# A change to a kernel

A Trainium2 kernel in raw Bass. Each change is traced through the code before it is run; then its result is given, and at the end why.

## The inputs

From the reference program:

~~~python
D_MODEL = 1024
BATCH = 1
SEQ = 256
DEPTH = 1
GDN_HEADS = 8
GDN_HEAD_DIM = 128
GDN_WIDTH = GDN_HEADS * GDN_HEAD_DIM
SSD_HEADS = 16
SSD_HEAD_DIM = 64
SSD_WIDTH = SSD_HEADS * SSD_HEAD_DIM
SSD_GROUPS = 2
SSD_STATE = 128
BC_WIDTH = SSD_GROUPS * SSD_STATE
MIX_WIDTH = GDN_WIDTH + SSD_WIDTH
CONV_K = 7
CHUNK = 64
N_EXPERTS = 16
EXPERT_FF = 512
EC_FACTOR = 2
EPS = 1e-6
DT_MIN = 1e-3
DT_MAX = 0.1
CONV_CH = 3 * GDN_WIDTH + SSD_WIDTH + 2 * BC_WIDTH
GATE_CH = GDN_WIDTH + SSD_WIDTH
SCALAR_CH = 4 * GDN_HEADS + 2 * SSD_HEADS
PROJ_OUT = CONV_CH + GATE_CH + SCALAR_CH
F32 = jnp.float32
DEPTH_2 = 2
BLOCK = 128
NEG = -1e30
MLA_HEADS = 8
MLA_Q_RANK = 256
MLA_KV_RANK = 128
MLA_NOPE = 64
MLA_ROPE = 32
MLA_V = 64
MLA_WIDTH = MLA_HEADS * MLA_V
ROPE_THETA = 10000.0
SWA_HEADS = 8
SWA_KV_HEADS = 2
SWA_GROUP = SWA_HEADS // SWA_KV_HEADS
SWA_HEAD_DIM = 64
SWA_WINDOW = 128
SWA_WIDTH = SWA_HEADS * SWA_HEAD_DIM
SWA_KV_WIDTH = SWA_KV_HEADS * SWA_HEAD_DIM
N_BRANCH = 3
def setup_inputs(seed=0):
    out = dict(first_inputs(seed))
    for name, value in second_inputs(seed + 1).items():
        if name != "x":
            out[name + "_2"] = value
    return out
def setup_inputs(seed=0):
    import zlib
    import numpy as np
    out = dict(_drawn_inputs(seed))
    spreads = {}
    factors = {'conv_b': 3.408,
     'gdn_norm_w': 4.728,
     'ssd_D': 5.606,
     'ssd_norm_w': 3.967,
     'norm2_w': 3.921,
     'b_ada_2': 2.773,
     'g_q_2': 8.0,
     'g_kv_2': 3.103,
     'sink_2': 28.578,
     'lam_k1_2': 8.0,
     'lam_k2_2': 19.842,
     'lam_q2_2': 2.817,
     'g_sub_2': 3.165}
    for name, (base, spread) in spreads.items():
        noise = np.random.default_rng([zlib.crc32(name.encode()), seed]).standard_normal(out[name].shape)
        drawn = base * np.exp(spread * noise) if base else spread * noise
        out[name] = __import__('jax').numpy.asarray(drawn.astype(out[name].dtype))
    for name, factor in factors.items():
        out[name] = (out[name] * factor).astype(out[name].dtype)
    return out
~~~

## The kernel

This version passes the check below. Parts that the changes do not touch are left out, as marked.

~~~python
import math
from contextlib import ExitStack
import concourse.bass as bass
from concourse import mybir
import numpy as np
P = 128
F32 = mybir.dt.float32
F32R = mybir.dt.float32r
ALU = mybir.AluOpType
ACT = mybir.ActivationFunctionType
AX_X = mybir.AxisListType.X
EPS = 1e-6
T = 256
TT = T // P
D = 1024
DK = D // P
GH, GD = 8, 128
# ... lines 18 to 20 left out
CONV_CH = 3 * GH * GD + SH * SP_ + 2 * SG * P
CT = CONV_CH // P
GATE_CH = GH * GD + SH * SP_
# ... lines 24 to 30 left out
NE, CAP, FF = 16, 32, 512
# ... lines 32 to 46 left out
BLK = 4096
RING = 5
COLW = 512
HI = 2048
COPIES = 16
IN_BIAS, IN_GATES, IN_MIXED, IN_TOKENS = RING, RING + 1, RING + 2, RING + 3
FIRST_PLACES = (3, 2, IN_BIAS, IN_GATES, 1, 0, RING - 1, IN_MIXED, IN_TOKENS)
NEXT_PLACES = FIRST_PLACES[:-1]
# ... lines 55 to 64 left out
MODS = 3 * DK
# ... lines 66 to 69 left out
        self.sem, self.names, self.n = sem, names.split(), 0
    def at(self, name, r=0):
        return r * len(self.names) + self.names.index(name) + 1
    def one(self, name):
        due = self.names[self.n % len(self.names)]
        assert due == name, (due, name)
        self.n += 1
        return 1
# ... lines 78 to 86 left out
def constants_mixer():
# ... lines 88 to 90 left out
    parts = [eye, np.ones((P, P)), col >= row, col <= row,
# ... lines 92 to 119 left out
def stream_plan():
    plan = [("w_in", 0, 0, DK, n * COLW, COLW) for n in range((CONV_CH + GATE_CH) // COLW)]
# ... lines 122 to 146 left out
def hybrid_kernel(nc, A, out, scratch):
    plan = stream_plan()
    parts_of = [(n, i, -(-k * w // HI)) for n, (name, _, _, k, _, w) in enumerate(plan) if name in SPLIT
                for i in range(-(-k * w // HI))]
    n1, n2 = (next(n for n, block in enumerate(plan) if block[0] == name) for name in ("w_gate", "w_in_2"))
    slot = [n % 2 if n < n1 else FIRST_PLACES[n - n1] if n < n1 + len(FIRST_PLACES) else NEXT_PLACES[(n - n1 - len(FIRST_PLACES)) % len(NEXT_PLACES)]
            if n < n2 else LAYER_SLOTS[(n - n2) % (RING - 1)] for n in range(len(plan))]
    ctx = ExitStack()
    with ctx:
        def sem(name):
            return ctx.enter_context(nc.semaphore(name))
# ... lines 158 to 163 left out
        bank = [ctx.enter_context(nc.psum_tensor(f"bank{i}", [P, 512], F32)) for i in range(8)]
        ring, ring_r = zip(*[twin(f"ring{i}", BLK) for i in range(RING - 1)])
# ... lines 166 to 183 left out
        n2_rows = sb("n2_rows", DK)
# ... lines 185 to 259 left out
        with ExitStack() as st:
            xn2, xn2_r = twin("xn2", TT, D, where=st)
            with ExitStack() as s2:
                xn2_hi = s2.enter_context(nc.sbuf_tensor("xn2_hi", [P, TT, D], F32R))
# ... lines 264 to 272 left out
            sel = w_hi_r[0][:, 0:TT * NE * CAP].rearrange("p (t n) -> p t n", t=TT)
# ... lines 274 to 276 left out
            xsT = sb("xsT", DK, NE * CAP, where=st)
# ... lines 278 to 281 left out
            halves = {IN_MIXED: (place_half[:], w_hi[1][:]),
# ... lines 283 to 286 left out
            lam = picks.rearrange("p a (l n) -> p (a l n)", l=L2).rearrange("p (a l n) -> p a l n", a=4, l=L2)
            lsum = sb("lsum", 2, L2, where=st)
# ... lines 289 to 332 left out
        landed = [sem(f"landed{i}") for i in range(IN_TOKENS + 1)]
# ... lines 334 to 344 left out
        def parts(block):
            name, i, k0, nk, c0, n = block
            if isinstance(i, tuple):
                return [A[name][0, e].rearrange("(p k) n -> p (k n)", p=P)[:, k0 * n:(k0 + nk) * n] for e in i]
            return [A[name][i].rearrange("(k p) n -> p k n", p=P)[:, k0:k0 + nk, c0:c0 + n]]
# ... lines 350 to 358 left out
        for h, (n, i, m) in enumerate(parts_of):
            name, l, _, _, c0, w = plan[n]
# ... lines 361 to 369 left out
        def part_views(h):
            n, i, m = parts_of[h]
            nk, w = plan[n][3], plan[n][5]
# ... lines 373 to 378 left out
        front_act = Steps(sem("front_act"), "rms n0 n1 n2 n3 n4 n5 n6 n7 beta lnd eg ed")
        front_dve = Steps(sem("front_dve"), "cols xn0 xn1 g gc halves rows done")
# ... lines 381 to 397 left out
        NAT = [(vnat, VT0, t, q) for t in range(TT) for q in range(2)] \
# ... lines 399 to 406 left out
        gdn_pe = [Steps(sem(f"gdn_pe{s}"), "P5 X5 Y5 P6 Y6 u S K2 Q2 u2 o") for s in range(2)]
# ... lines 408 to 411 left out
        ssd_y_pe = Steps(sem("ssd_y_pe"), "y")
# ... lines 413 to 425 left out
        mix_gdn, mix_ssd = Steps(sem("mix_gdn"), "pair"), Steps(sem("mix_ssd"), "mixed")
        delta_norm, token_norm = sem("delta_norm"), sem("token_norm")
        mix_sums = Steps(sem("mix_sums"), "ssd")
        mixT_pe = Steps(sem("mixT_pe"), "bank")
# ... lines 430 to 434 left out
        n_out = next(n for n, block in enumerate(plan) if block[0] == "w_out")
        def wo_piece(q):
            n, at = n_out + q // 4, q % 4 * HI // 2
            return [v[slot[n]][:, at:at + HI // 2].rearrange("p (k n) -> p k n", k=2) for v in (ring, ring_r)] + [wo_home[q % 4]]
# ... lines 439 to 444 left out
        pre_act = Steps(sem("pre_act"), "lam")
        pre_dve = Steps(sem("pre_dve"), "table lam mod g0 g1 g2 g3 f0 f1")
        table_out = sem("table_out")
        rt_act = Steps(sem("rt_act"), "n0 n1 n2 squares exp hi0 hi1")
# ... lines 449 to 451 left out
        gat_pe = Steps(sem("gat_pe"), "k")
        gat_act = Steps(sem("gat_act"), "k")
        sw_pe = Steps(sem("sw_pe"), "bank")
        sw_dve = Steps(sem("sw_dve"), "bank")
# ... lines 456 to 462 left out
        ln_act = Steps(sem("ln_act"), "n0 n1 n2 n3")
# ... lines 464 to 485 left out
        def proj_jobs(b):
# ... lines 487 to 489 left out
            if b == 0:
                return [[("nat", 0, 512, t, [(cqkv[:, t, :], 0, 416, ACT.Copy, 1.0), (zb[:, t, 0:96], 416, 512, ACT.Silu, 1.0)]),
                         ("nat", 0, 416, t, [(zb[:, t, 96:512], 0, 416, ACT.Silu, 1.0)])] for t in range(TT)]
            if b == 1:
                return [[("T", i * 256, 256, None, [(flat(qbT[:, 2 * i:2 * i + 2, :]), 0, 512, ACT.Copy, DS ** -0.5)])
                         for i in range(2)],
                        [("T", 0, 128, None, [(kbT[:, 0, :], 0, 256, ACT.Copy, 1.0)]),
                         ("both", 0, 256, None, [(vb[:, t, :], 256 * t + 128, 256 * t + 256, ACT.Copy, 1.0) for t in range(TT)])],
                        [("nat", 0, 512, t, [(zb[:, t, :], 0, 512, ACT.Silu, 1.0)]) for t in range(TT)]]
            return [[("T", i * 256, 256, None, [(flat(dst[:, 2 * i:2 * i + 2, :]), 0, 512, ACT.Copy, s)]) for i in range(2)]
                    for dst, s in ((qcT, DD ** -0.5), (kcT, 1.0))] + \
                   [[("nat", 0, 512, t, [(vc[:, t, :], 0, 512, ACT.Copy, 1.0)]) for t in range(TT)]]
# ... lines 502 to 521 left out
            return cols[:, c:c + 1]
        block = ctx.enter_context(nc.Block())
        @block.sync
        def _(sp):
            sp.dma_start(xres[:], A["x"][0].rearrange("(t p) d -> p t d", p=P)).then_inc(load_x, 16)
            sp.dma_start(eye[:], A["tri"][:, 0, :]).then_inc(load_eye, 16)
            for i, (name, at, lo, n) in enumerate(ROW_LOADS):
                sp.dma_start(rows[at % P:at % P + n, at // P, :], A[name + "_rows"][lo:lo + n, :]).then_inc(load_rows, 16)
            sp.dma_start(wscal[:], A["w_in"][0].rearrange("(k p) n -> p k n", p=P)[:, :, PROJ - SCAL:PROJ]
                         ).then_inc(load_small, 16)
            for dst, name in ((brow, "dtb"), (arow, "alog"), (drow, "ssd_D")):
                lo = 0
                for part in (A[name] if isinstance(A[name], list) else [A[name]]):
# ... lines 535 to 549 stand in the diff
                    sp.wait_ge(table_out, 16)
                    for q in range(P // COPIES):
# ... lines 552 to 565 stand in the diff
                    for i in range(2):
                        sp.dma_start(w_r[:, :, i * NE:(i + 1) * NE], A["w_router"][0].rearrange("(k p) e -> p k e", p=P)
                                     ).then_inc(load_router, 16)
                    for src, at, n_rows in LATE_ROW_LOADS:
                        sp.dma_start(rows[at - V_GPOST:at - V_GPOST + n_rows, 4, :], src).then_inc(load_late_rows, 16)
                    sp.dma_start(slots[:], A["slots"]).then_inc(load_router, 16)
                    sp.dma_start(n2_rows[:], A["norm2_w"][0].rearrange("(p k) -> p k", p=P)).then_inc(load_router, 16)
            sp.wait_ge(cmb_dve.sem, cmb_dve.at("done1"))
            for i in range(4):
                t, half = i // 2, i % 2
                sp.wait_ge(x_done, i + 1)
                sp.dma_start(out[0, t * P:(t + 1) * P, half * COLW:(half + 1) * COLW], xres[:, t, half * COLW:(half + 1) * COLW]
                             ).then_inc(stored, 16)
            sp.wait_ge(stored, 4 * 16)
        @block.tensor
        def _(pe):
            taken = [0]
            def take(name):
                n = taken[0]
                taken[0] += 1
                got, i, _, nk, _, w = plan[n]
                assert got == name, (got, name)
                pe.wait_ge(landed[slot[n]], arrived(n))
                if not isinstance(i, tuple):
                    return ring[slot[n]][:, 0:nk * w].rearrange("p (k n) -> p k n", k=nk)
                halves_ = halves.get(slot[n]) or [ring[slot[n]][:, j * nk * w:(j + 1) * nk * w] for j in range(2)]
                return [v.rearrange("p (k n) -> p k n", k=nk) for v in halves_]
# ... lines 593 to 598 left out
            def take_split(name):
                n = taken[0]
                taken[0] += 1
                assert plan[n][0] == name and parts_of[part[0]][:2] == (n, 0), (plan[n], name)
                return parts_of[part[0]][2]
            def next_part():
# ... lines 605 to 607 left out
                _, lo, hi = part_views(h)
# ... lines 609 to 613 left out
            def mm(o, lhsT, rhs, start=True, stop=True):
                return release(nc.tensor.matmul(o, lhsT, rhs, start=start, stop=stop))
# ... lines 616 to 623 left out
            for i, n in enumerate(ROWS_IN):
# ... lines 625 to 659 left out
            for n in range(CONV_CH // COLW):
# ... lines 661 to 668 left out
                if n == 1:
                    pe.wait_ge(load_tri, 16)
                    pe.wait_ge(front_dve.sem, front_dve.at("g"))
                    for i, m in enumerate(("fw", "bw", "ones")):
                        last = mm(bank[5][:, i * 96:(i + 1) * 96], TRI[m], g[:].rearrange("p c n -> p (c n)"))
                    last.then_inc(front_pe.sem, front_pe.one("cs"))
                if n == 3:
                    pe.wait_ge(front_dve.sem, front_dve.at("halves"))
# ... lines 677 to 722 left out
            def nat_bank(i):
                dst, t0, t, q = NAT[i]
# ... lines 725 to 791 left out
            for r in range(GH // 2):
# ... lines 793 to 859 left out
                for s in range(2):
                    h = 2 * r + s
                    p_, d_, a_ = gdn_pe[s], gdn_dve[s], gdn_act[s]
                    pe.wait_ge(d_.sem, d_.at("r", r))
                    for i, (c, d) in enumerate(SECOND):
# ... lines 865 to 868 left out
                for s in range(2):
                    h = 2 * r + s
                    p_, d_, a_ = gdn_pe[s], gdn_dve[s], gdn_act[s]
                    pe.wait_ge(a_.sem, a_.at("u", r))
                    pe.wait_ge(d_.sem, d_.at("u2", r))
                    for c, (f, w_) in enumerate(((0, 3), (2, 1))):
# ... lines 875 to 885 left out
            def mix_transposes(i, b):
# ... lines 887 to 890 left out
                if i == 4:
                    pe.wait_ge(mix_ssd.sem, 1)
# ... lines 893 to 899 left out
                last.then_inc(mixT_pe.sem, 1)
            for u in range(8):
# ... lines 902 to 926 left out
                last.then_inc(ssd_y_pe.sem, ssd_y_pe.one("y"))
# ... lines 928 to 945 left out
            for k8 in range(2):
                for half in range(2):
                    take("w_out")
                    for j in range(4):
# ... lines 950 to 963 left out
                        _, w_lo, w_high = wo_piece(q)
                        for t in range(TT):
                            if q == 0 and t == 1:
                                pe.wait_ge(ssdy_dve.sem, 4)
                            for k in range(2):
                                m = DK * k8 + 2 * j + k
                                tokens = slice(t * P, (t + 1) * P)
# ... lines 971 to 978 left out
            pe.wait_ge(load_router, 64)
            pe.wait_ge(rt_act.sem, rt_act.at("n1"))
            logit_sums(0)
            logit_sums(1).then_inc(rt_pe.sem, rt_pe.one("sums"))
            pe.wait_ge(rt_dve.sem, rt_dve.at("sums"))
            for t in range(TT):
                last = mm(bank[4][:, t * NE:(t + 1) * NE], work[:, t * P:(t + 1) * P], same)
            last.then_inc(rt_pe.sem, rt_pe.one("logits"))
            pe.wait_ge(rt_dve.sem, rt_dve.at("aff"))
            for t in range(TT):
                last = tr(bank[5][0:NE, t * P:(t + 1) * P], aff[:, t, :])
            last.then_inc(rt_pe.sem, rt_pe.one("affT"))
            pe.wait_ge(rt_dve.sem, rt_dve.at("mask"))
# ... lines 992 to 1012 stand in the diff
                    for j in range(4):
                        gi, t = 2 * i + j // 2, j % 2
                        last = tr(q4(bank[6 + i], j), selw[:, t, gi * P:(gi + 1) * P])
                    last.then_inc(sw_pe.sem, 1)
            def norm_rows():
                pe.wait_ge(pre_dve.sem, pre_dve.at("mod"))
                pe.wait_ge(sw_dve.sem, 2)
                for i in range(6):
                    if i >= 2:
                        pe.wait_ge(pre_dve.sem, pre_dve.at(f"g{i - 2}"))
                    for j in range(4):
                        l, k = i // 2, 4 * (i % 2) + j
                        col = modc[:, l * MODS + 2 * DK + k:l * MODS + 2 * DK + k + 1] if l < L2 else cols[:, V_FN + k:V_FN + k + 1]
# ... lines 1026 to 1032 left out
            def combine_next():
                if combined[0] == (0, 0):
                    pe.wait_ge(pre_dve.sem, pre_dve.at("f1"))
# ... lines 1036 to 1039 left out
            for gi in range(NE // EG):
                if gi:
                    pe.wait_ge(ex_dve.sem, ex_dve.at("h", gi - 1))
                for pair in range(2):
                    for i_block, (name, k0) in enumerate(pair_order(gi * EG + 2 * pair)):
                        o = ("w_gate", "w_up").index(name)
                        w = take(name)
                        for k in range(DK // 2):
                            if gi == pair == 0 and i_block in (0, 2):
                                pe.wait_ge(gat_act.sem, k0 + k + 1)
                            for i in range(2):
                                j = 2 * pair + i
                                e = gi * EG + j
                                last = mm(bank[o][j * CAP:(j + 1) * CAP, :], xsT[:, k0 + k, e * CAP:(e + 1) * CAP],
# ... lines 1054 to 1066 stand in the diff
                for j in range(4):
                    last = tr(q4(bank[2], j), hid[:, gi % 2, j::FF // P])
                last.then_inc(ex_pe.sem, ex_pe.one("hT"))
                pe.wait_ge(ex_act.sem, ex_act.at("hT", gi))
                if gi:
                    pe.wait_ge(ex_dve.sem, ex_dve.at("y0", gi - 1))
                    pe.wait_ge(ex_act.sem, ex_act.at("y1", gi - 1))
                for pair in range(2):
                    for k0 in range(0, FF // P, 2):
                        w = take("w_down")
                        for half in range(2):
                            for k in range(2):
                                for i in range(2):
                                    j = 2 * pair + i
                                    at = (k0 + k) * P + j * CAP
                                    last = mm(bank[4 + half][j * CAP:(j + 1) * CAP, :], hidT[:, gi % 2, at:at + CAP],
                                              w[i][:, k, half * 512:(half + 1) * 512], k0 + k == 0, k0 + k == FF // P - 1)
                            if pair and k0:
# ... lines 1085 to 1093 left out
            def at(pair, *index):
                return [v[index] for v in pair]
            every = slice(None)
            def job_bank(ahead=0):
                n = pj_pe.n + ahead
                _, j = branch_of(n)
# ... lines 1100 to 1102 left out
            def channel_job(w, n, o):
                for i in range(n // P):
                    for k in range(DK):
                        last = mm3(o[:, i * T:(i + 1) * T], at(w, every, k, slice(i * P, (i + 1) * P)), at(xs, every, k),
                                   k == 0, k == DK - 1)
                last.then_inc(pj_pe.sem, pj_pe.one("job"))
            def gate_sums(w, t, c, o):
                for k in range(DK):
                    last = mm3(o[:, c * T:(c + 1) * T], at(xs, every, k, slice(t * P, (t + 1) * P)), at(w, every, k),
# ... lines 1112 to 1130 left out
            def first_jobs(l, t, sections):
# ... lines 1132 to 1134 left out
                for ws, (kind, lo, n, _, _) in zip(sections, proj_jobs(0)[t]):
# ... lines 1136 to 1140 left out
                    for c in range(m):
                        if t == 0:
                            ws.append(next_part())
                        for k in range(DK):
                            if ws is sections[0] and c == 0 and k == DK // 2:
                                pe.wait_ge(xs_dve.sem, xs_dve.at(f"x{2 * t + 1}", l))
                            last = mm3(o[:, c * n // m:(c + 1) * n // m], at(xs, every, k, slice(t * P, (t + 1) * P)), at(ws[c], every, k),
# ... lines 1148 to 1153 left out
            for l in range(L2):
# ... lines 1155 to 1159 left out
                for b in range(3):
# ... lines 1161 to 1164 left out
                    for section in proj_jobs(b)[1:] if b else []:
                        m = take_split("w_in_2")
                        if section[0][0] == "T" and m > 1:
                            for _, _, n, _, _ in section:
# ... lines 1169 to 1171 left out
                        elif m == 1:
                            w = next_part()
                            for kind, lo, n, t, _ in section:
                                o = job_bank()
                                for i in range(1 if kind == "T" else TT):
                                    for k in range(DK):
                                        if kind == "T":
                                            ops_ = at(w, every, k, slice(0, P)), at(xs, every, k)
                                        else:
                                            ops_ = at(xs, every, k, slice(i * P, (i + 1) * P)), at(w, every, k)
# ... lines 1182 to 1184 left out
                        else:
                            o = [job_bank(), job_bank(1)]
                            for c in range(m):
                                w = next_part()
                                n = section[0][2] // m
                                for t in range(TT):
                                    for k in range(DK):
                                        last = mm3(o[t][:, c * n:(c + 1) * n], at(xs, every, k, slice(t * P, (t + 1) * P)),
# ... lines 1193 to 1196 left out
                    if b == 0:
# ... lines 1198 to 1226 left out
                        for i in range(8):
                            src = qm if i < 4 else kf
# ... lines 1229 to 1233 left out
                            last.then_inc(tq_pe.sem, tq_pe.one("bank"))
# ... lines 1235 to 1307 left out
                        last.then_inc(ot_pe.sem, ot_pe.one("bank"))
# ... lines 1309 to 1325 left out
                        last.then_inc(ot_pe.sem, ot_pe.one("bank"))
# ... lines 1327 to 1352 left out
                        last.then_inc(yt_pe.sem, yt_pe.one("bank"))
# ... lines 1354 to 1372 left out
        def _(act):
# ... lines 1374 to 1378 left out
            def f(o, i, fn, scale=1.0, bias=0.0, **kw):
                return nc.scalar.activation(o, i, fn, scale=scale, bias=bias, **kw)
# ... lines 1381 to 1404 left out
            def conv_silu(n):
                if n in conv_mine(True):
                    act.wait_ge(conv_pool.sem, conv_mine(True).index(n) + 1)
                else:
                    act.wait_ge(conv_dve.sem, conv_mine(False).index(n) + 1)
# ... lines 1410 to 1413 left out
            def inverse_norms(i0):
# ... lines 1415 to 1419 left out
                if i0 == 0:
                    act.wait_ge(front_dve.sem, front_dve.at("gc"))
                    f(lnd[:], lnd[:], ACT.Ln).then_inc(front_act.sem, front_act.one("lnd"))
                    f(eg[:], gc[:], ACT.Exp).then_inc(front_act.sem, front_act.one("eg"))
                    f(ed[:], ed[:], ACT.Exp).then_inc(front_act.sem, front_act.one("ed"))
                for i in range(i0, i0 + 4):
                    f(nsq[i], nsq[i], ACT.Exp, scale=-0.5).then_inc(norm_act.sem, 1)
            act.wait_ge(margins, 1)
            for n in range(CT):
# ... lines 1429 to 1438 left out
                if n in conv_mine(True):
                    if conv_mine(True).index(n):
                        act.wait_ge(conv_pool.sem, conv_mine(True).index(n))
# ... lines 1442 to 1458 left out
            def nat_copy(i):
                dst, t0, t, q = NAT[i]
# ... lines 1461 to 1465 left out
                f(o, v, ACT.Copy).then_inc(nat_out.sem, 1)
# ... lines 1467 to 1501 left out
            for r in range(GH // 2):
                if r:
                    delta_squares(r - 1)
                def each():
                    for s in range(2):
                        yield s, 2 * r + s, gdn_pe[s], gdn_dve[s], gdn_act[s], gdn_pool[s]
                def rows_out(n):
                    act.wait_ge(ada_pe.sem, ada_pe.at("rows", n))
                    f(ntmp[:, n % 2, :], bank[6][:], ACT.Copy).then_inc(ada_act.sem, ada_act.one("rows"))
# ... lines 1511 to 1514 left out
                for s, h, p_, d_, a_, o_ in each():
                    act.wait_ge(p_.sem, p_.at("X5", r))
                    f(X[s], bank[1 + 3 * s][:].rearrange("p (i n) -> p i n", i=4), ACT.Copy).then_inc(a_.sem, a_.one("X5"))
                rows_out(n2_)
                for s, h, p_, d_, a_, o_ in each():
                    act.wait_ge(p_.sem, p_.at("Y6", r))
                    f(Y[s], bank[2 + 3 * s][:].rearrange("p (i n) -> p i n", i=4), ACT.Copy).then_inc(a_.sem, a_.one("Y6"))
                for s, h, p_, d_, a_, o_ in each():
                    act.wait_ge(d_.sem, d_.at("us", r))
                    f(U[s][:, 0:2, :], bank[6 + s][:, 0:2 * P].rearrange("p (i n) -> p i n", i=2), ACT.Copy
                      ).then_inc(a_.sem, a_.one("u"))
                for s, h, p_, d_, a_, o_ in each():
                    act.wait_ge(p_.sem, p_.at("S", r))
                    f(LT[:, h, 2:4, :], bank[3 * s][:, 0:2 * P].rearrange("p (i n) -> p i n", i=2), ACT.Copy
                      ).then_inc(a_.sem, a_.one("S"))
                for s, h, p_, d_, a_, o_ in each():
                    act.wait_ge(p_.sem, p_.at("Q2", r))
                    for i, (c, d) in enumerate(((1, 0), (0, 1))):
                        last = f(QS[s][:, c, :], bank[6 + s][:, i * P:(i + 1) * P], ACT.Copy,
                                 scale=eg[:, c, d * GH + h:d * GH + h + 1])
                    last.then_inc(a_.sem, a_.one("Q2"))
            def ssd_exps(u):
# ... lines 1537 to 1539 left out
                for d in range(2):
                    for j in range(2):
                        for c in range(TT):
                            n, h = slice((2 * j + c) * P, (2 * j + c + 1) * P), d * SH + 2 * u + j
                            last = f(EE[u % 2][:, d, n], bank[1 + u % 2 + 3 * d][:, n], ACT.Exp, bias=lnd[:, c, h:h + 1])
                last.then_inc(ssd_exp.sem, ssd_exp.one("unit"))
            def state_copy(v):
                act.wait_ge(ssds_pe.sem, ssds_pe.at("h", v))
                f(hst[v % 2], bank[3][:], ACT.Copy).then_inc(ssds_act.sem, 1)
            ssd_exps(0)
            act.wait_ge(ssdh_pe.sem, 1)
            f(cbs.rearrange("p g n -> p (g n)"), bank[0][:], ACT.Copy).then_inc(ssdh_act.sem, ssdh_act.one("cb"))
# ... lines 1552 to 1555 left out
            def mix_copy(i):
                act.wait_ge(mixT_pe.sem, i + 1)
# ... lines 1558 to 1560 left out
                if i < 4:
                    last = f(mixT_hi[0][:, 2 * i:2 * i + 2, :], b[:].rearrange("p (a n) -> p a n", a=2), ACT.Copy,
                             scale=cols[:, V_GDN:V_GDN + 1])
                else:
                    for j in range(2):
                        v = V_SSD + 2 * (i - 4) + j
                        last = f(mixT_hi[1][:, 2 * (i - 4) + j, :], b[:, j * T:(j + 1) * T], ACT.Copy, scale=cols[:, v:v + 1])
                last.then_inc(mixT_act.sem, 1)
            def out_high(q):
                act.wait_ge(landed[slot[n_out + q // 4]], arrived(n_out + q // 4))
                act.wait_ge(wo_read, q - 3)
                raw_, _, hi = wo_piece(q)
                f(hi, raw_, ACT.Copy).then_inc(wo_hi.sem, wo_hi.one("piece"))
# ... lines 1574 to 1598 left out
            def token_squares(q):
                half, t = q // 2, q % 2
                act.wait_ge(out_dve.sem, q + 1)
                return f(xn2[:, t, half * COLW:(half + 1) * COLW], xres[:, t, half * COLW:(half + 1) * COLW], ACT.Square,
                         scale=1.0 / math.sqrt(D), accum_out=small[:, q:q + 1])
            def token_copies(b):
                act.wait_ge(rt_pe.sem, rt_pe.at(f"x{b}"))
                for j in range(2):
                    k = 2 * b + j
                    last = f(xT[:, k, :], bank[b][:, j * T:(j + 1) * T], ACT.Copy, scale=cols[:, V_N2 + k:V_N2 + k + 1])
                last.then_inc(rt_act.sem, rt_act.one(f"n{b}"))
            token_squares(0)
            token_squares(1)
            token_copies(0)
            token_copies(1)
            token_squares(2)
            token_copies(2)
            token_squares(3).then_inc(rt_act.sem, rt_act.one("squares"))
            act.wait_ge(token_norm, 1)
            def high_part(t):
                f(xn2[:, t, :], xres[:, t, :], ACT.Copy, scale=small[:, 6 + t:7 + t])
                f(xn2_hi[:, t, :], xres[:, t, :], ACT.Copy, scale=small[:, 6 + t:7 + t]).then_inc(rt_act.sem, rt_act.one(f"hi{t}"))
            act.wait_ge(rt_dve.sem, rt_dve.at("max"))
            for t in range(TT):
                last = f(aff[:, t, :], aff[:, t, :], ACT.Exp, scale=small[:, 6 + t:7 + t], accum_out=stat[:, 2 + t:3 + t])
# ... lines 1624 to 1634 stand in the diff
                    act.wait_ge(ex_pe.sem, ex_pe.at("hT", gi - 2))
                f(hid[:, gi % 2, :], bank[0][:], ACT.Silu).then_inc(ex_act.sem, ex_act.one("silu"))
                act.wait_ge(ex_pe.sem, ex_pe.at("hT", gi))
                f(hidT[:, gi % 2, :], bank[2][:], ACT.Copy).then_inc(ex_act.sem, ex_act.one("hT"))
                act.wait_ge(ex_pe.sem, ex_pe.at("y1", gi))
                f(ysb[gi][:, 512:1024], bank[5][:], ACT.Copy).then_inc(ex_act.sem, ex_act.one("y1"))
            warm(ACT.Sqrt)
            def combine_squares(t):
                act.wait_ge(cmb_dve.sem, cmb_dve.at(f"h{t}"))
                link(f(hid[:].rearrange("p a n -> p (a n)"), xres[:, t, :], ACT.Square, accum_out=small[:, 8 + t:9 + t]))
                rms(small[:, 8 + t:9 + t], small[:, 10 + t:11 + t], D).then_inc(cmb_act.sem, cmb_act.one(f"t{t}"))
            def do_job(job):
                act.wait_ge(pj_pe.sem, pj_act.n + 1)
                o = bank_of(pj_act.n)
                for dst, lo, hi, fn, s in job[4]:
                    last = f(dst, o[:, lo:hi], fn, scale=s)
# ... lines 1651 to 1659 left out
            def ln_copies(l, t):
                for i in range(2):
                    act.wait_ge(ln_pe.sem, ln_pe.at(f"x{2 * t + i}", l))
                    for j in range(4):
                        k = 4 * i + j
                        last = f(xT[:, k, t * P:(t + 1) * P], bank[2 * t + i][:, j * P:(j + 1) * P], ACT.Identity,
                                 scale=s_col[:, l, k:k + 1], bias=modc[:, l * MODS + k:l * MODS + k + 1])
                    last.then_inc(ln_act.sem, ln_act.one(f"n{2 * t + i}"))
            def latent_squares(t):
                act.wait_ge(pj_act.sem, pj_act.n)
                for i, (lo, n) in enumerate(((0, RQ), (RQ, RKV))):
# ... lines 1671 to 1679 left out
            for l in range(L2):
                for b in range(3):
# ... lines 1682 to 1702 left out
                    if b == 0:
                        act.wait_ge(mp_pe.sem, mp_pe.at("c0", l))
                        for i in range(2):
                            v = V_GQ + 2 * l + i
                            last = f(cqT[:, i, :], bank[0][:, i * T:(i + 1) * T], ACT.Copy, scale=cols[:, v:v + 1])
                        last.then_inc(mp_act.sem, mp_act.one("c0"))
                        act.wait_ge(mp_pe.sem, mp_pe.at("c1", l))
                        f(cqT[:, 2, :], bank[1][:, 0:T], ACT.Copy, scale=cols[:, V_GKV + l:V_GKV + l + 1]
                          ).then_inc(mp_act.sem, mp_act.one("c1"))
                        for dst, widths in ((qm, ((0, 512), (512, 256))), (kvm, ((0, 512), (512, 512)))):
                            for t in range(TT):
                                for lo, n in widths:
                                    do_job((0, 0, 0, 0, [(dst[:, t, lo:lo + n], 0, n, ACT.Copy, 1.0)]))
                        warm(ACT.Exp)
                        for i in range(8):
                            act.wait_ge(tq_pe.sem, 8 * l + i + 1)
                            dst = qmT if i < 4 else kmT
                            f(dst[0:QK_M, 2 * (i % 4):2 * (i % 4) + 2, :], bank[i % 2][0:QK_M, :].rearrange("p (a n) -> p a n", a=2),
                              ACT.Copy).then_inc(tq_act.sem, tq_act.one("bank"))
                        if n_b:
                            act.wait_ge(bo_dve.sem, 4 * n_b)
                        for t in range(TT):
                            act.wait_ge(gt_pe.sem, groups(n_b) + t + 1)
                            f(gs[:, t, 0:512], bank[2 + t][:], ACT.Tanh, scale=0.5).then_inc(gt_act.sem, gt_act.one("group"))
                    def token_extras(t):
                        r = 2 * n_b + t
                        if b == 1:
                            act.wait_ge(un_max.sem, 8 * n_b + 4 * t + 4)
                            f(smx[:, t, :], smx[:, t, :], ACT.Exp).then_inc(to_act.sem, to_act.one("t"))
# ... lines 1732 to 1738 left out
                    def heads_out(i):
# ... lines 1740 to 1744 left out
                        f(o, bank[4 + i][:].rearrange("p (a n) -> p a n", a=o.shape[1]), ACT.Copy,
                          scale=g_sub[:, l:l + 1] if b == 2 else 1.0).then_inc(ot_act.sem, ot_act.one("bank"))
# ... lines 1747 to 1750 left out
                    def gates_out(half):
                        if n_b:
                            act.wait_ge(bo_dve.sem, 4 * n_b)
                        for t in range(TT):
                            act.wait_ge(gt_pe.sem, groups_end(n_b) - 4 + 2 * half + t + 1)
                            f(gs[:, t, half * 512:(half + 1) * 512], bank[6 + t][:], ACT.Tanh, scale=0.5
                              ).then_inc(gt_act.sem, gt_act.one("group"))
                    for it in range(UNITS + 1):
                        if it < UNITS:
# ... lines 1760 to 1765 left out
                            for m in range(2):
                                src = bank[u % 2][:, m * T:(m + 1) * T] if b == 0 else prob[:, u % 2, m, :]
# ... lines 1768 to 1772 left out
                        if it >= 1:
# ... lines 1774 to 1778 left out
                            f(probT[:, u % 2, 0:w_], bank[2 + u % 2][:, 0:w_], ACT.Copy).then_inc(un_pT.sem, un_pT.one("unit"))
# ... lines 1780 to 1799 left out
                      ).then_inc(yt_act.sem, yt_act.one("bank"))
# ... lines 1801 to 1816 left out
        def _(dve):
# ... lines 1818 to 1856 left out
            def decay_sums():
# ... lines 1858 to 1865 left out
                tt(gl, gc[:], gh.bitcast(F32), ALU.subtract).then_inc(front_dve.sem, front_dve.one("halves"))
# ... lines 1867 to 2006 left out
            def ssd_out(u):
# ... lines 2008 to 2010 left out
                dve.wait_ge(ssd_y_pe.sem, ssd_y_pe.at("y", u))
# ... lines 2012 to 2036 left out
                last.then_inc(mixT_dve.sem, mixT_dve.one("bank"))
# ... lines 2038 to 2043 left out
            for u in range(8):
                if u >= 2:
                    dve.wait_ge(ssd_y_pe.sem, ssd_y_pe.at("y", u - 2))
# ... lines 2047 to 2096 left out
            last.then_inc(mix_ssd.sem, mix_ssd.one("mixed"))
# ... lines 2098 to 2106 left out
            tt(table[0:n, :], bank[2][0:n, :], rel_c[0:n, 2 * T:4 * T], ALU.add
               ).then_inc(pre_dve.sem, pre_dve.one("table"))
# ... lines 2109 to 2133 left out
            src = bank[5][0:NE, 0:T]
            for i in range(CAP // 8):
                dst = work if i % 2 == 0 else affT
                link(nc.vector.max(best[0:NE, :], src[0:NE, :]))
                link(nc.vector.match_replace(dst[0:NE, :], best[0:NE, :], src[0:NE, :], -1.0))
                src = dst
# ... lines 2140 to 2147 left out
            for t in range(TT):
                tt(sv[t], lg[:, t, :].unsqueeze(2).to_broadcast(tec), slots[:].unsqueeze(1).to_broadcast(tec), ALU.is_equal
                   ).then_inc(rt_dve.sem, rt_dve.one(f"sel{t}"))
# ... lines 2151 to 2157 left out
            nc.vector.tensor_reduce(lsum[:].rearrange("p a l -> p (a l)"), lam[:, 0:2].rearrange("p a l n -> p (a l) n"),
                                    AX_X, ALU.add).then_inc(pre_dve.sem, pre_dve.one("lam"))
            link(tt(modc[:], modc[:], cols[:, V_BADA:V_BADA + L2 * MODS], ALU.add))
            dve.wait_ge(pre_act.sem, pre_act.at("lam"))
# ... lines 2162 to 2169 left out
            last.then_inc(pre_dve.sem, pre_dve.one("mod"))
            for i in range(2):
                dve.wait_ge(sw_pe.sem, i + 1)
                nc.vector.tensor_copy(selwT[:, 2 * i:2 * i + 2, :], bank[6 + i][:].rearrange("p (a n) -> p a n", a=2)
                                      ).then_inc(sw_dve.sem, 1)
            for gi in range(NE // EG):
# ... lines 2176 to 2179 left out
                if gi == 2:
                    for i, name in enumerate(("g0", "g1", "g2", "g3", "f0", "f1")):
# ... lines 2182 to 2184 left out
                        nc.vector.tensor_copy(v, bank[7 if i % 2 == 0 else 3][:]).then_inc(pre_dve.sem, pre_dve.one(name))
# ... lines 2186 to 2201 left out
            dve.wait_ge(pre_dve.sem, pre_dve.at("f1"))
# ... lines 2203 to 2350 left out
                        ins.then_inc(os_dve.sem, os_dve.one("bank"))
# ... lines 2352 to 2393 left out
                        dve.wait_ge(w2_act.sem, w2_act.at(("half", "rms")[half] + str(t), l))
# ... lines 2395 to 2416 left out
        def _(pool):
# ... lines 2418 to 2436 left out
            for d, dst in ((0, Uin), (1, Uraw)):
                one = bass.AP(tensor=blocks.tensor, offset=d * SQ * SQ, ap=[[2 * SQ * SQ, 64], [1, SQ * SQ]])
                pool.dma_start(dst[64 * d:64 * d + 64, :], one).then_inc(blocks_in, 16)
# ... lines 2440 to 2462 left out
            for v in range(4):
                gi, c = v // 2, v % 2
                col = 2 * GH + c * SH + gi * 8
                for s in range(2):
                    pool.wait_ge(gdn_pe[s].sem, gdn_pe[s].at("K2", v))
# ... lines 2468 to 2482 left out
            pool.wait_ge(landed[slot[n_out]], arrived(n_out))
            for q in range(4):
                raw_, _, hi = wo_piece(q)
# ... lines 2486 to 2504 left out
            pool.wait_ge(mixT_pe.sem, 8)
            pool.wait_ge(pre_dve.sem, pre_dve.at("table"))
# ... lines 2507 to 2519 left out
            for i, n in enumerate(("q1", "q2", "k1", "k2")):
                pool.dma_start(lam[:, i], A[f"lam_{n}_2"].unsqueeze(0).to_broadcast([P, L2, DD])).then_inc(load_att, 16)
            for o, src in ((rot[:], A["att"][:, 0:TT * ROPE].rearrange("p (t n) -> p t n", t=TT)),
                           (sink[:], A["sink_2"].unsqueeze(0).to_broadcast([P, L2, HS]))):
                pool.dma_start(o, src).then_inc(load_att, 16)
            pool.wait_ge(sw_pe.sem, 2)
            for q in range(2 * len(parts_of)):
                n = parts_of[q // 2][0]
                raw_, _, hi = piece(q)
                if q % 2 == 0:
                    pool.wait_ge(landed[slot[n]], arrived(n))
# ... lines 2531 to 2533 left out
                    elif home == "q0":
                        pool.wait_ge(*block_free(max(m for m in range(n2) if slot[m] == RING - 1)))
                    if plan[n][0] == "w_out_2" and home == "q0" or home == "p":
                        pool.wait_ge(un_V.sem, 8 * (3 * plan[n][1] + (3 if home == "q0" else 0)))
                    if home == "g":
                        pool.wait_ge(bo_dve.sem, 12 * plan[n][1])
# ... lines 2540 to 2568 left out
~~~

## The check

Each version is built for the chip and then run in the instruction-level simulator with its race detector on. The run must end, and the outputs must be finite and agree with the reference within bounds. A version can fail by a data race, a semaphore race, a deadlock, NaN or inf, wrong values, a read of memory that it has not written, or a refusal by the build. The simulator fills memory that was never written with NaN and refuses most reads of bytes that still belong to an earlier tile. The race detector takes semaphore waits and drains, with what follows from them, as order. Queue order serves between TensorE's matmuls and transposes, except in the row-tile case below; on another engine it does not order a compute instruction's write after an earlier compute instruction's read, whatever the distance. It also counts as data races, when nothing orders them, two engines on one PSUM bank and 32-partition quadrant, reads included; two matmuls from different row tiles of one tiling mode into one bank and quadrant; and two Pool instructions in which different Q7 cores both read or both write the same 16 partitions, the cores being counted from each operand's start partition. A wait on an engine's compute instruction covers its earlier compute instructions. Most reads of SBUF or PSUM bytes last written under another tensor's name are refused, padding included.

## Change 1, to the kernel above

~~~diff
--- before.py
+++ after.py
@@ -535,15 +535,28 @@
                     n = part.shape[-1]
                     sp.dma_start(dst[:, lo:lo + n], part.to_broadcast([P, n])).then_inc(load_small, 16)
                     lo += n
-            for n, (name, _, _, nk, _, w) in enumerate(plan):
+            def load(n, only=None):
+                _, i_, _, nk, _, w = plan[n]
+                for i, src in enumerate(parts(plan[n])):
+                    if only in (None, i):
+                        if slot[n] in halves:
+                            dst = halves[slot[n]][i]
+                        else:
+                            dst = ring[slot[n]][:, i * nk * w:(i + 1) * nk * w]
+                        if not isinstance(i_, tuple):
+                            dst = dst.rearrange("p (k n) -> p k n", k=nk)
+                        sp.dma_start(dst, src).then_inc(landed[slot[n]], 16)
+            in_mixed, in_tokens = (n1 + FIRST_PLACES.index(place_) for place_ in (IN_MIXED, IN_TOKENS))
+            for n in range(len(plan)):
+                if n1 <= n < n1 + 3:
+                    continue
                 if slot[n] in slot[:n]:
                     sp.wait_ge(*block_free(max(m for m in range(n) if slot[m] == slot[n])))
-                if n == n1:
-                    sp.wait_ge(mix_ssd.sem, 1)
+                if n == n1 + 3:
+                    sp.wait_ge(mixT_pe.sem, 8)
+                    load(in_mixed, 0)
                 if n >= n1 and slot[n] in (RING - 1, IN_MIXED) and slot[n] not in slot[n1:n]:
                     sp.wait_ge(out_pe.sem, 4)
-                if n >= n1 and slot[n] == IN_GATES and slot[n] not in slot[n1:n]:
-                    sp.wait_ge(mixT_pe.sem, 8)
                 if slot[n] == IN_TOKENS:
                     sp.wait_ge(rt_pe.sem, rt_pe.at("sums"))
                 if n == n2 + 3:
@@ -552,14 +565,17 @@
                         falling = bass.AP(tensor=tables.tensor, offset=P - 1 - q * COPIES,
                                           ap=[[(HS + HD) * 2 * T - 1, COPIES], [2 * T, HS + HD], [1, BIAS_W]])
                         sp.dma_start(bias[q * COPIES:(q + 1) * COPIES], falling).then_inc(bias_in, 16)
-                for i, src in enumerate(parts(plan[n])):
-                    if slot[n] in halves:
-                        dst = halves[slot[n]][i]
-                    else:
-                        dst = ring[slot[n]][:, i * nk * w:(i + 1) * nk * w]
-                    if not isinstance(plan[n][1], tuple):
-                        dst = dst.rearrange("p (k n) -> p k n", k=nk)
-                    sp.dma_start(dst, src).then_inc(landed[slot[n]], 16)
+                load(n, {in_mixed: 1, in_tokens: 0}.get(n))
+                if n == n_out + 1:
+                    for s in range(2):
+                        sp.wait_ge(gdn_pe[s].sem, gdn_pe[s].at("o", GH // 2 - 1))
+                    load(n1)
+                    sp.wait_ge(ssd_y_pe.sem, 8)
+                    load(n1 + 1)
+                    load(in_tokens, 1)
+                if n == n_out + 2:
+                    sp.wait_ge(mix_ssd.sem, 1)
+                    load(n1 + 2)
                 if n == 0:
                     sp.dma_start(tri[:], A["tri"]).then_inc(load_tri, 16)
                 if n == 1:
@@ -992,21 +1008,25 @@
             for t in range(TT):
                 last = tr(bank[4][:, t * NE:(t + 1) * NE], seqs[0:NE, t * P:(t + 1) * P])
             last.then_inc(rt_pe.sem, rt_pe.one("posn"))
-            def gather(k0):
+            def gather(k0, half):
                 for k in range(k0, k0 + 4):
-                    if k >= 4:
-                        pe.wait_ge(gat_act.sem, k - 3)
+                    q = DK * half + k
+                    o, picked = bank[4 + q % 4][:, 0:T], slice(half * T, (half + 1) * T)
+                    if q >= 4:
+                        pe.wait_ge(gat_act.sem, q - 3)
+                    if q == DK + 2:
+                        pe.wait_ge(sw_dve.sem, 2)
                     for t in range(TT):
-                        if k == 0:
+                        if q == 0:
                             pe.wait_ge(rt_dve.sem, rt_dve.at("sel1"))
-                        mm(bank[4 + k % 4][:], xn2_hi[:, t, k::DK], sel[:, t, :], t == 0, False)
+                        mm(o, xn2_hi[:, t, k::DK], sel[:, t, picked], t == 0, False)
                     for t in range(TT):
-                        if k == 0:
+                        if q == 0:
                             pe.wait_ge(rt_pool.sem, t + 1)
-                        last = mm(bank[4 + k % 4][:], xn2_r[:, t, k::DK], sel[:, t, :], False, t == TT - 1)
+                        last = mm(o, xn2_r[:, t, k::DK], sel[:, t, picked], False, t == TT - 1)
                     last.then_inc(gat_pe.sem, 1)
             pe.wait_ge(rt_act.sem, rt_act.at("hi1"))
-            gather(0)
+            gather(0, 0)
             def select_weights():
                 pe.wait_ge(rt_dve.sem, rt_dve.at("selw"))
                 for i in range(2):
@@ -1054,13 +1074,15 @@
                                           w[i][:, k, :], k0 + k == 0, k0 + k == DK - 1)
                         block_read()
                         if gi == pair == 0 and i_block == 1:
-                            gather(4)
+                            gather(4, 0)
                         if gi == NE // EG - 1:
                             combine_next()
                         if pair and k0:
                             last.then_inc(ex_pe.sem, ex_pe.one(("gate", "up")[o]))
                     if gi == 0 and pair == 0:
                         select_weights()
+                        gather(0, 1)
+                        gather(4, 1)
                 if gi == 2:
                     norm_rows()
                 pe.wait_ge(ex_dve.sem, ex_dve.at("h", gi))
@@ -1624,11 +1646,14 @@
             last.then_inc(rt_act.sem, rt_act.one("exp"))
             high_part(0)
             high_part(1)
-            for k in range(DK):
-                act.wait_ge(gat_pe.sem, k + 1)
-                f(xsT[:, k, :], bank[4 + k % 4][:], ACT.Copy, scale=n2_rows[:, k:k + 1]).then_inc(gat_act.sem, 1)
-            act.wait_ge(pre_dve.sem, pre_dve.at("lam"))
-            f(lsum[:], lsum[:], ACT.Exp).then_inc(pre_act.sem, pre_act.one("lam"))
+            for q in range(2 * DK):
+                half, k = q // DK, q % DK
+                act.wait_ge(gat_pe.sem, q + 1)
+                f(xsT[:, k, half * T:(half + 1) * T], bank[4 + q % 4][:, 0:T], ACT.Copy, scale=n2_rows[:, k:k + 1]
+                  ).then_inc(gat_act.sem, 1)
+                if q == DK - 1:
+                    act.wait_ge(pre_dve.sem, pre_dve.at("lam"))
+                    f(lsum[:], lsum[:], ACT.Exp).then_inc(pre_act.sem, pre_act.one("lam"))
             for gi in range(NE // EG):
                 act.wait_ge(ex_pe.sem, ex_pe.at("gate", gi))
                 if gi >= 2:
~~~

### Trace

1. Hunks in order.
- SP loop: the body becomes `load(n, only)`. Blocks n1 to n1+2 are skipped in the loop and issued at n_out+1 and n_out+2. Half 0 of IN_MIXED is issued at n1+3, half 1 of IN_TOKENS at n_out+1. It touches `landed`, ring 3, ring 2, the IN_BIAS place, and waits on `gdn_pe`, `ssd_y_pe`, `mix_ssd`, `mixT_pe`.
- `gather(k0, half)`: 16 groups of 256 columns in banks 4 to 7, with a new wait on `sw_dve`.
- Call sites: (0,0) before the experts, (4,0) after i_block 1, (0,1) and (4,1) after `select_weights`.
- ACT: 16 evacuations into `xsT` halves; the `lsum` exponential moves to q = 7.

2. Places. `FIRST_PLACES` gives n1: 3, n1+1: 2, n1+2: IN_BIAS (5), n1+3: IN_GATES (6), n1+4: 1, n1+5: 0, n1+6: 4, n1+7: IN_MIXED (7), n1+8: IN_TOKENS (8). PE takes `w_out` four times, so n1 = n_out+4, with w_out in rings 0 and 1. Are all blocks loaded exactly once? n1 and n1+1 at n_out+1, n1+2 at n_out+2, the rest by the loop. in_mixed gets 0 then 1; in_tokens gets 1 then 0. `only in (None, i)` selects correctly for 0 as well as 1. Each loaded block is complete.

3. Can a `landed` wait be met too early? `landed` is per place. The split blocks are the first users of places 7 and 8, and each half adds 16, so the block reaches 32 only with both. In NEXT_PLACES the second use of place 3 is n1+9, still after `block_free(max(...))`, which is n1. No later block of that place is in flight together with an early half.

4. Could SP hang? At n_out+1 it waits for `gdn_pe[s].at("o", 3)` = 3·11+11 = 44, the last increment of four rounds. PE reaches it without w_out, since blocks before n_out are already issued. Then `ssd_y_pe` ≥ 8: eight units, all before the w_out loop. At n_out+2 `block_free(n_out)` comes first, and n_out and n_out+1 are loaded, then `mix_ssd` ≥ 1, a DVE step that precedes the second four mix transposes. At n1+3 `mixT_pe` ≥ 8 is met during w_out, whose four blocks SP has issued by then. No cycle.

5. Are the early destinations dead? n1+2 keeps its `mix_ssd` wait; n1+3 keeps `mixT_pe` 8. The wait for place 4 and for `w_hi[1]` remains, `out_pe` ≥ 4, since it stands before `load(n, 1)`. Ring 3 now depends only on both final "o" steps, ring 2 and the second tokens half on `ssd_y_pe` 8, and `place_half` on `mixT_pe` 8. What overlays these places is in lines left out, so last readers on ACT, DVE or Pool cannot be checked. This stays an open risk, not a finding.

6. Removed wait: `if n == n1: wait mix_ssd`. It used to stand before n1+3 and later too. SP still passes `mix_ssd` ≥ 1 at n_out+2, earlier in its queue, so all loads from n_out+3 on keep it.

7. Gather by hand. q = 0: bank 4, columns 0:256, no free wait. q = 3: bank 7. q = 4: bank 4, `gat_act` ≥ 1. q = 7: bank 7, ≥ 4. q = 8: bank 4, ≥ 5, the evacuation of q = 4. q = 11: bank 7, ≥ 8. q = 15: bank 7, ≥ 12, the evacuation of q = 11. Each wait covers the previous user of that bank. `start` at t == 0 clears bits in that bank only; the gate and up groups still open at `gather(4, 0)` live in banks 0 and 1.

8. `select_weights` writes banks 6 and 7. Has ACT read q = 6 and 7? On i_block 2 PE waits `gat_act` ≥ k0+k+1. `pair_order` is left out; since x rows 4 to 7 exist only after `gather(4, 0)`, i_block 2 with k0 = 4 reaches 8. Even apart from that, the transposes and their waits are unmoved relative to the first eight groups.

9. DVE then reads banks 6 and 7. q = 10 uses bank 4+2 = 6; `if q == DK + 2` waits `sw_dve` ≥ 2, both copies, which also covers bank 7 at q = 11. q = 8 and 9 use banks 4 and 5, untouched by the selection. The bank conflict is excluded.

10. Does that new wait deadlock? DVE's copies follow `mod`, which waits `pre_act.at("lam")`. ACT gives it at q == DK-1 = 7, before waiting for `gat_pe` 9. It waits `pre_dve.at("lam")`, which DVE gives before its own wait. PE has already given `sw_pe` 2. Leaving the exponential after q = 15 would have closed a cycle; the move opens it. The waits among the hidden lines before "mod" cannot be read.

11. Does PE read `xsT` too soon? Experts 0 to 7 use columns 0:256, so gi = 0 and 1 need only half 0; pair 0 waits through 8 and pair 1 follows. gi = 2 starts at e = 8, column 256. There is no explicit wait for 16. Yet PE waits `ex_act.at("hT", 0)`, and ACT issues that after all 16 evacuations; a wait on an engine's compute instruction covers its earlier compute instructions. The same wait protects banks 4 and 5 (q = 12, 13) before the first `w_down`, and banks 6 and 7 before `norm_rows`.

12. The inputs live longer: `xn2_hi`, `xn2_r`, `sel` are now read after `sw_pe` 2. Pool waits exactly `sw_pe` ≥ 2 before its w_in_2 pieces. Could it overwrite them? At q = 0 it also waits `landed[slot[n]]` for a block at n2 or later. There are 12 blocks a group, so n2 = n1+48; SP gets there only through `block_free` of late expert blocks, whose PE reads follow every gather. Pool is ordered.

13. `xn2_hi` belongs to `s2`, which closes before `sel` and `xsT` are named, so its bytes are reusable. ACT's `hid`, `hidT` and `ysb` writes come after q = 15, hence after the PE reads. DVE's `selwT` write comes after `sw_pe` but beside the second gather; if it overlays `xn2_hi` or `sel`, that is a race. Its allocation is left out, as is that of `selw`. No printed line shows an overlap.

14. Legality: moving 256 float32r columns, output 1 KiB in one bank, ACT source `bank[...][:, 0:T]` and a 256-wide destination agree. `n2_rows[:, k:k+1]` uses k = q % 8, right for both halves.

15. Weighing. Counts, banks and the one tempting cycle close on printed lines. Residual doubt is over hidden overlays: ring 3 after "o", and `selwT` beside the longer-lived gather operands. The riskiest new access visible is the q = 10 write to bank 6 after DVE's copy, closed by `pe.wait_ge(sw_dve.sem, 2)`. The forecast is a pass, with a data race as the likeliest alternative.

Verdict before the run: it passes the check (chance of passing: 73 in 100).

### Result

The version passed the check. It also gave the right result on a Trainium2 chip.

## Why change 1 passed

A near version deadlocked:

~~~text
DeadlockException: Deadlock detected!
simulate(): machine quiescent with 67 timeline(s) still parked — deadlock:
  core 0 I-11128: parked on SemWait { wait: SyncWait { sync_type: semaphore, id: 108, ant_name: Some("landed3"), wait_mode: sem_ge_imm, wait_value: Some(208), wait_reg: None }, receive_overhead_ns: 35 }
  core 0 I-178: parked on SemWait { wait: SyncWait { sync_type: semaphore, id: 114, ant_name: Some("used"), wait_mode: sem_ge_imm, wait_value: Some(34), wait_reg: None }, receive_overhead_ns: 0 }
[cut]
~~~

From that version to this one:

~~~diff
--- before.py
+++ after.py
@@ -1652,6 +1652,7 @@
                 f(xsT[:, k, half * T:(half + 1) * T], bank[4 + q % 4][:, 0:T], ACT.Copy, scale=n2_rows[:, k:k + 1]
                   ).then_inc(gat_act.sem, 1)
-            act.wait_ge(pre_dve.sem, pre_dve.at("lam"))
-            f(lsum[:], lsum[:], ACT.Exp).then_inc(pre_act.sem, pre_act.one("lam"))
+                if q == DK - 1:
+                    act.wait_ge(pre_dve.sem, pre_dve.at("lam"))
+                    f(lsum[:], lsum[:], ACT.Exp).then_inc(pre_act.sem, pre_act.one("lam"))
             for gi in range(NE // EG):
                 act.wait_ge(ex_pe.sem, ex_pe.at("gate", gi))
~~~

The tightest place is the selection weights' use of banks 6 and 7. `select_weights()` writes both and DVE copies them out. The second-half gather then returns to bank 6 at q = 10, so `if q == DK + 2: pe.wait_ge(sw_dve.sem, 2)` is needed. In DVE's order those copies stand after `dve.wait_ge(pre_act.sem, pre_act.at("lam"))`. ACT therefore has to give `lam` without needing group 10. It does so after q = 7, under `if q == DK - 1`.

The near version gave `lam` after all sixteen copies. That is a cycle in the code: PE at q = 10 waits for `sw_dve`, DVE waits for `lam`, and ACT at q = 10 waits for `gat_pe` ≥ 11.

The message names none of the three; both printed timelines are likely downstream. `used` ≥ 34 is likely SP waiting for PE to free a block. `landed3` ≥ 208 fits Pool waiting for the first `w_in_2` block: place 3 has six expert blocks (n1, then n1+9 to n1+41 by eights) of 32 each, 192, plus 16. The lines that differ only move `lam`, so they pin the cause.

The deciding rule comes from the code: a wait on an in-order queue must not stand before the increment that its own producer needs.

The trace in hindsight. Step 10 decided it: it traced PE, DVE and ACT and foretold the near version's cycle. Steps 7 and 9 recount correctly, and so does step 11 except for the banks of `norm_rows`.

Step 5 overstates: ring 3 "now depends only on both final "o" steps". SP issues `load(n1)` after `load(n_out + 1)`, so it has also passed that block's `block_free` wait. The conclusion is unaffected.

Steps 5 and 13 rested on left-out allocations; the race detector's pass settles for the simulator that neither ring 3 nor `selwT` conflicts there. Step 8 guessed `pair_order`, and its fallback, "unmoved relative to the first eight groups", leans on the old code. Step 12 does not need the hidden `LAYER_SLOTS`: SP issues in order, and before it loads n1+47 it has waited for `block_free` of n1+39, whose reads follow every gather. That Pool's pieces start at n2 rests on a left-out line, `SPLIT`. Step 11 named banks 6 and 7 for `norm_rows`, but DVE's printed copies of g0 to f1 read `bank[7 if i % 2 == 0 else 3]`, so they are 7 and 3. The order it found still covers bank 7.

To carry over. When a change adds a wait in the middle of a producer's loop, follow the awaited engine back through its earlier waits, and check that the loop's consumer gives the needed signal before it asks for the blocked trip.
